# A change to a kernel

A Trainium2 kernel in raw Bass. Each change is traced through the code before it is run; then its result is given, and at the end why.

## The inputs

From the reference program:

~~~python
D_MODEL = 1024
BATCH = 1
SEQ = 512
DEPTH = 2
EPS = 1e-6
DA_HEADS = 8
DA_QK_DIM = 64
DA_V_DIM = 2 * DA_QK_DIM
DA_WIDTH = DA_HEADS * DA_V_DIM
Q_BLOCK = 128
ML_HEADS = 4
ML_QK_DIM = 128
ML_V_DIM = 256
ML_WIDTH = ML_HEADS * ML_V_DIM
ML_CHUNK = 128
CONV_WIDTH = 4
SG_GROUPS = 8
SG_CHUNK = 128
SG_WIDTH = 2 * D_MODEL
SG_GROUP_DIM = SG_WIDTH // SG_GROUPS
EVEN_SIZES = (
    DA_HEADS * 2 * DA_QK_DIM,
    DA_HEADS * 2 * DA_QK_DIM,
    DA_WIDTH,
    DA_WIDTH,
    2 * ML_HEADS * ML_QK_DIM,
    ML_WIDTH,
    ML_HEADS,
    ML_HEADS,
    ML_WIDTH,
    ML_WIDTH,
)
EVEN_IN = sum(EVEN_SIZES)
ODD_SIZES = (SG_WIDTH, SG_WIDTH, SG_WIDTH)
ODD_IN = sum(ODD_SIZES)
DEPTH_2 = 1
N_META = 16
CONV_WIDTH_2 = 3
D_CONV = D_MODEL
CONV_GROUPS = 16
SB_HEAD_DIM = 64
SB_HEADS = 16
D_ATTN = SB_HEADS * SB_HEAD_DIM
N_BRANCH = 2
D_IN = 3 * D_CONV + 3 * D_ATTN + N_BRANCH * D_MODEL
D_FF = 2816
RMS_EPS = 1e-6
_drawn_inputs = setup_inputs
def setup_inputs(seed=0):
    out = dict(first_inputs(seed))
    for name, value in second_inputs(seed + 1).items():
        if name != "x":
            out[name + "_2"] = value
    return out
def setup_inputs(seed=0):
    import zlib
    import numpy as np
    out = dict(_drawn_inputs(seed))
    spreads = {}
    factors = {'l0_b_igate': 64.0,
     'l0_conv_b': 3.16,
     'l0_lambda_q2': 5.565,
     'l0_lambda_k2': 27.493,
     'b_gate_2': 8.0,
     'l0_lambda_q1': 64.0,
     'l0_lambda_k1': 64.0}
    for name, (base, spread) in spreads.items():
        noise = np.random.default_rng([zlib.crc32(name.encode()), seed]).standard_normal(out[name].shape)
        drawn = base * np.exp(spread * noise) if base else spread * noise
        out[name] = __import__('jax').numpy.asarray(drawn.astype(out[name].dtype))
    for name, factor in factors.items():
        out[name] = (out[name] * factor).astype(out[name].dtype)
    return out
~~~

## The kernel

This version passes the check below. Parts that the changes do not touch are left out, as marked.

~~~python
import math
from contextlib import ExitStack
import concourse.bass as bass
from concourse import mybir
ALU = mybir.AluOpType
ACT = mybir.ActivationFunctionType
F32 = mybir.dt.float32
F32R = mybir.dt.float32r
BF16 = mybir.dt.bfloat16
AX_X = mybir.AxisListType.X
P = 128
EPS = 1e-6
# ... lines 13 to 43 left out
):
    _, T, D = x.shape
    KD = D // P
    NT = T // P
# ... lines 48 to 52 left out
    QD = l0_lambda_q1.shape[0]
    HD = D // (2 * QD)
    HM = l0_b_igate.shape[0]
# ... lines 56 to 61 left out
    GROWS = 32 + HM
    MAP = [slice(c * QD, (c + 1) * QD) for c in range(2)]
# ... lines 64 to 88 left out
    for r, rows in enumerate(ROWS):
        at = 0
# ... lines 91 to 95 left out
    with ExitStack() as ctx:
        def sem(name):
            return ctx.enter_context(nc.semaphore(name))
        def sems(stage, names):
            return {n: sem(f"{stage}_{n}") for n in names.split()}
# ... lines 101 to 117 left out
        ones = sb(const, "ones", [P, P])
# ... lines 119 to 161 left out
        A = region(2 * KD * TA * 4)
# ... lines 163 to 189 left out
        r_nm = sb(b_, "r_nm", [GROWS, T], F32R)
        r_iw = sb(b_, "r_iw", [GROWS, T], F32R)
        r_mt = sb(again(A, (2 * KD - 1) * T * 4), "r_mt", [GROWS, T], F32R)
# ... lines 193 to 196 left out
        g_nm = sb(a_, "g_nm", [HM, T])
        g_iw = sb(a_, "g_iw", [HM, T])
        g_mt = sb(a_, "g_mt", [HM, T])
# ... lines 200 to 222 left out
        kl = [sb(r, f"kl{i}", [P, 2, T], F32R) for i, r in enumerate((a_, w_))]
        ysb = sb(again(W, 224352 - 187488), "ysb", [P, T])
        w_ = again(W)
        def turns(*tensors):
            at, ends, made = w_[1], [], []
# ... lines 228 to 291 left out
        s_vt = sb(w_, "s_vt", [P, 2, NT, P])
        s_vm = sb(w_, "s_vm", [2 * NM, NP, P])
        s_vmp = sb(w_, "s_vmp", [P, 2, P])
# ... lines 295 to 306 left out
        s_aT = sb(w_, "s_aT", [P, 2, NT, P])
        s_aTm = sb(w_, "s_aTm", [P, P])
# ... lines 309 to 330 left out
        oo, aux = oa[:, 0:1, :], oa[:, 1:2, :]
# ... lines 332 to 335 left out
        x_in = [sem(f"x_in{t}") for t in range(NT)]
        raw_in = [sem(f"raw_in{s}") for s in range(NSLOT)]
        hi_done = sem("hi_done")
        lo_done = sem("lo_done")
# ... lines 340 to 346 stand in the diff
        DA = sems("diff", "qhi khi qk v vturned vtok tanh zs scores nmax exp probs turned probsT pv square o mean power "
                          "scaled oturned y yhi ylo")
        ML = sems("mlstm", "conv_in conv silu_t qk v vturned vtok kturned ktok rows spread dmask enm products weights "
                           "update state den num tanh_o h square sums mean power diag spread_r tanh_z zs y yhi "
                           "ylo")
        SV = sems("spatial", "loaded masked turned half gelu sums mean power")
        SU = sems("gating", "gelu tanh z scaled mixed y yhi ylo")
        MX = sems("mix", "half q k v b c x g conv vturned vtok z log w a turned probsT pv o ychi yclo pc "
                         "meta_step ahi alo pa mhi mlo")
        GATE_STEP = {name: i + 1 for i, name in enumerate("f log rows weights turned columns".split())}
        LAM_STEP = {name: i + 1 for i, name in enumerate("dots products exp lam".split())}
        META_STEP = {name: i + 1 for i, name in enumerate(
            "even scores logs weights probs turned probsT values out".split())}
        HL = sems("halo", "step")
        SETUP_META = {name: i + 1 for i, name in enumerate("square power scaled turned rounded split".split())}
        HALO_STEP = {name: i + 1 for i, name in enumerate(
            "part kept whole added turned square1 sum1 mean1 power1 square2 sum2 mean2 power2 split".split())}
        FF = sems("ffn", "half u conv gelu y yhi ylo")
# ... lines 365 to 372 left out
        HN, FN = TA // 2, TF // 2
# ... lines 374 to 384 left out
        def column(name, k=0):
            r, at = col[name]
            return cols[r][:, bass.ds(at + k, 1)]
# ... lines 388 to 444 left out
        def _(pool):
            for m in (ident, ident_b, mask_le, mask_lt, mask_ge, mask_meta):
                pool.memset(m[:], 0.0)
            zeros = pool.memset(own_head[:], 1.0)
            zeros.then_inc(S["zeros"], 1)
            pool.wait_ge(S["zeros"], 1)
# ... lines 451 to 463 left out
            pool.affine_select(out=own_head[:, QD:P], in_=own_head[:, QD:P], compare_op=ALU.is_ge, fill=0.0, base=-NM,
                               pattern=[[0, QD]], channel_multiplier=1).then_inc(S["consts"], 1)
            for r in (1, 2):
                for name, src in ROWS[r]:
                    a = col[name][1]
                    pool.dma_start(vrow[a:a + src.shape[0], r, :], src).then_inc(S["rows_in"], 16)
            pool.dma_start(mt[:, :], meta_tokens_2).then_inc(S["meta_in"], 16)
            pool.dma_start(gmeta[:, :], g_pre_mix_2[0].partition_broadcast(NM)).then_inc(S["meta_in"], 16)
# ... lines 472 to 475 left out
            def row_power(ready, n, dst, src, done):
                pool.wait_ge(ready, n)
                rows, width = src.shape
                eps(pool.tensor_scalar(src, src, EPS, None, ALU.add))
                pool.tensor_tensor(dst, src, half[0:rows, 0:width], ALU.pow).then_inc(done, 1)
            def power1(q, t):
                row_power(N["summed"], NT * (q - 1) + t + 1, n_rs[:, t:t + 1], n_ms[:, t:t + 1], N["power1"])
            def power2(q, t):
                row_power(N["squared"], NT * q + t + 1, n_rs[:, NT + t:NT + t + 1], n_ms[:, NT + t:NT + t + 1],
                          N["power2"])
            pool.wait_ge(S["ones"], 1)
# ... lines 487 to 492 stand in the diff
                power(ML["mean"], ML["power"], i + 1)
            for t in range(NT):
                power1(1, t)
                power2(1, t)
# ... lines 497 to 515 left out
            row_power(HL["step"], HALO_STEP["mean1"], hl_rs[:, 0, :], hl_ms[:, 0, :], HL["step"])
            power1(3, 2)
            row_power(HL["step"], HALO_STEP["mean2"], hl_rs[:, 1, :], hl_ms[:, 1, :], HL["step"])
# ... lines 519 to 524 left out
        def _(act):
# ... lines 526 to 553 left out
            def round_row(q, t):
                act.wait_ge(N["turned"], NT * q + t + 1)
# ... lines 556 to 560 left out
            act.wait_ge(S["ones"], 1)
# ... lines 562 to 568 left out
            for j, v in enumerate((l0_lambda_q1, l0_lambda_k1, l0_lambda_q2, l0_lambda_k2)):
                act.dma_start(lamv[:, j, :], v.rearrange("(a d) -> a d", a=1)).then_inc(S["first_in"], 16)
            round_row(0, 2)
            round_row(0, 3)
            for name, src in ROWS[0]:
                a = col[name][1]
                act.dma_start(vrow[a:a + src.shape[0], 0, :], src).then_inc(S["first_in"], 16)
            for j, v in enumerate((l0_b_igate, l0_b_fgate)):
                act.dma_start(bif[:, j:j + 1], v.rearrange("(d a) -> d a", a=1)).then_inc(S["first_in"], 16)
            split(G_0 + 2)
            act.wait_ge(S["meta_in"], 32)
            act.activation(squares0[0:NM, :], mt[:], ACT.Square, scale=D ** -0.5,
                           accum_out=m_ms[:, 0:1]).then_inc(S["meta_step"], 1)
            split(G_0 + AHEAD)
            finished(G_0)
            act.activation(gate[:], pj[0:2 * HM, 0, :], ACT.Copy).then_inc(G["copied"], 1)
            act.wait_ge(G["copied"], 1)
            act.dma_start(gf[:], gate[HM:2 * HM, :]).then_inc(G["moved_f"], 16)
            act.wait_ge(S["meta_step"], SETUP_META["turned"])
            act.activation(x_hi[:, :, 0:NM], rb[:, 0, 0:KD * NM].rearrange("p (k t) -> p k t", k=KD),
                           ACT.Copy).then_inc(S["meta_step"], 1)
            def gate_steps(b):
                if b == 1:
                    act.wait_ge(G["step"], GATE_STEP["f"])
                    link(act.activation(gt[:], gf[:], ACT.Abs))
                    link(act.activation(gt[:], gt[:], ACT.Exp, scale=-1.0))
                    act.activation(gt[:], gt[:], ACT.Ln, bias=1.0).then_inc(G["step"], 1)
                if b == 3:
                    act.wait_ge(G["step"], GATE_STEP["rows"])
# ... lines 598 to 603 left out
                    ins.then_inc(G["step"], 1)
# ... lines 605 to 611 left out
            def square_o(hd):
                act.wait_ge(DA["pv"], (hd + 1) * NT)
                for t in range(NT):
                    at = slice(t * P, (t + 1) * P)
# ... lines 616 to 620 left out
            def head(hd, par, prev=True, prev2=True):
                for b in range(4):
# ... lines 623 to 650 left out
                    if not prev and b == 1:
                        act.wait_ge(S["lam_step"], LAM_STEP["products"])
                        act.activation(lame[:], aux[:, 0, 8:10], ACT.Exp).then_inc(S["lam_step"], 1)
# ... lines 654 to 660 left out
            def taken(b):
                finished(M_0 + b)
                src = pj[:, (M_0 + b) % 2, :]
                if b < 2:
                    act.activation(m_cvin0[:, b, KW - 1:KW - 1 + T], src, ACT.Copy).then_inc(ML["conv_in"], 1)
# ... lines 666 to 699 left out
            act.activation(o_sb[:], oo[:, 0, :], ACT.Copy).then_inc(DA["o"], 1)
# ... lines 701 to 705 left out
            act.activation(m_enm0[:], oo[:, 0, :], ACT.Exp, scale=-1.0).then_inc(ML["enm"], 1)
# ... lines 707 to 724 left out
            def ml_head(hd):
# ... lines 726 to 732 left out
                act.activation(m_cvin[:, 0, KW - 1:KW - 1 + T], bk(0), ACT.Copy).then_inc(ML["conv_in"], 1)
# ... lines 734 to 858 left out
            def weights(pr, d):
                n, j = (d + 1) * P, pr * NT + d
                act.wait_ge(MX["w"], j + 1)
                need(act, MX["turned"], j)
                act.activation(s_am[:], s_e[:, :, 0:NM], ACT.Exp)
                act.activation(s_a[:, :, 0:n], s_e[:, :, NM:NM + n], ACT.Exp).then_inc(MX["a"], 1)
            def take(t, p, par, hf, first, src=None):
# ... lines 866 to 872 left out
                elif t == 2:
# ... lines 874 to 876 left out
                    at = slice(NM + hf * FN, NM + (hf + 1) * FN)
# ... lines 878 to 1054 left out
        def _(pe):
# ... lines 1056 to 1094 left out
            def part(n, dst, hi, lo, tok, done=None, start=True):
                slot, _ = weight_slot(n, 0, 0)
                pe.wait_ge(lo_done, n + NSLOT + 1)
                for k in range(KD):
                    pe.matmul(dst, w_hi[:, slot, k, :], hi[:, k, tok], start=(start and k == 0), stop=False,
                              skip_group_check=True)
                    pe.matmul(dst, w_hi[:, slot, k, :], lo[:, k, tok], start=False, stop=False,
                              skip_group_check=True)
                    ins = pe.matmul(dst, w_lo[:, slot, k, :], hi[:, k, tok], start=False, stop=(k == KD - 1),
                                    skip_group_check=True)
# ... lines 1105 to 1184 left out
            def scores(hd, qt, par):
                j, n = hd * NT + qt, (qt + 1) * P
                q, k, lo, new = qs[par], km[par], kl[par], slice(qt * P, (qt + 1) * P)
# ... lines 1188 to 1190 left out
                for c in range(2):
                    pe.matmul(zz[:, c, 0:n], q[:, c, new], k[:, c, 0:n], start=True, stop=False, skip_group_check=True)
                    pe.matmul(zz[:, c, 0:n], q[:, c, new], lo[:, c, 0:n], start=False, stop=False,
                              skip_group_check=True)
                for c in range(2):
                    ins = pe.matmul(zz[:, c, qt * P:n], ident_b[:], mask_le[:], start=False, stop=True,
                                    skip_group_check=True)
# ... lines 1198 to 1313 left out
            for c in range(NT):
                ins = pe.matmul(zz[:, 0, c * P:(c + 1) * P], ident_b[:], mask_ge[:], start=False, stop=(c == NT - 1),
                                skip_group_check=True)
# ... lines 1317 to 1330 left out
            pe.matmul(tt[:, 0, :], m_sel0[:], r_iw[:], start=True, stop=True).then_inc(ML["spread"], 1)
            pe.wait_ge(DA["o"], HD)
            pe.matmul(oo[:, 0, :], m_sel0[:], r_mt[:], start=True, stop=True).then_inc(ML["spread"], 1)
# ... lines 1334 to 1336 left out
            for c, dst in enumerate((zz, tt, oo)):
                if c == 1:
                    pe.wait_ge(ML["weights"], 2)
# ... lines 1340 to 1358 left out
            for c in range(1, NT):
                ch = slice(c * P, (c + 1) * P)
                ins = pe.matmul(zz[:, 1, ch], m_c0[:, c - 1, P:2 * P], m_qw[:, 0, ch], start=False, stop=(c == NT - 1),
                                skip_group_check=True)
# ... lines 1363 to 1376 left out
            def ml_head(hd):
# ... lines 1378 to 1394 left out
                pe.wait_ge(ML["conv_in"], hd * 2 + 1)
                proj(2)
                pe.wait_ge(ML["rows"], hd + 1)
                pe.matmul(tt[:, 0, :], m_sel[:], r_iw[:], start=True, stop=True).then_inc(ML["spread"], 1)
                pe.matmul(oo[:, 0, :], m_sel[:], r_mt[:], start=True, stop=True).then_inc(ML["spread"], 1)
                pe.matmul(zz[:, 0, :], m_sel[:], r_nm[:], start=True, stop=True)
                for c in range(NT):
                    ins = pe.matmul(zz[:, 0, c * P:(c + 1) * P], ident_b[:], mask_ge[:], start=False, stop=(c == NT - 1),
                                    skip_group_check=True)
                ins.then_inc(ML["spread"], 1)
                pe.wait_ge(ML["conv_in"], hd * 2 + 2)
# ... lines 1406 to 1417 left out
                pe.wait_ge(ML["weights"], hd * 2 + 2)
# ... lines 1419 to 1479 left out
            ins.then_inc(SV["turned"], 1)
            for b, dst in enumerate((oo, aux)):
                ins = pe.matmul(dst[:, 0, :], ones[0:1, :], brow[:, b * NT:(b + 1) * NT, :], start=True, stop=True)
            ins.then_inc(SV["turned"], 1)
# ... lines 1484 to 1510 left out
            def halves(n, it, per, half_done, hi, lo, at, width, free, ready=None, middle=None):
                if ready:
                    for hf in range(2):
                        free(hf)
                    toks = [slice(at + hf * width, at + (hf + 1) * width) for hf in range(2)]
                    abreast(ready, [(n, pj[:, hf, 0:width], hi, lo, toks[hf], tile_done if hf else half_done)
# ... lines 1517 to 1520 left out
                for hf in range(2):
# ... lines 1522 to 1524 left out
                    tok = slice(at + hf * width, at + (hf + 1) * width)
                    dst = pj[:, hf, 0:width]
                    for k in range(KD):
                        pe.matmul(dst, w_hi[:, slot, k, :], hi[:, k, tok], start=(k == 0), stop=False)
                        pe.matmul(dst, w_hi[:, slot, k, :], lo[:, k, tok], start=False, stop=False)
                        ins = pe.matmul(dst, w_lo[:, slot, k, :], hi[:, k, tok], start=False, stop=(k == KD - 1))
                    ins.then_inc(tile_done if hf else half_done, 1)
            def pair_scores(pr, d, par):
# ... lines 1533 to 1535 left out
                rows = [slice(c * QD, (c + 1) * QD) for c in range(2)]
# ... lines 1537 to 1540 left out
                for c, r in enumerate(rows):
                    pe.matmul(zz[:, c, 0:meta + n], s_q[r, par, q0:q0 + P], s_k[r, par, NM - meta:NM + n],
                              start=True, stop=False, skip_group_check=True)
                if d == NT - 2:
                    for c, r in enumerate(rows):
                        pe.matmul(zz[:, c, NM + n:2 * NM + n], s_q[r, par, q0 + P:q0 + 2 * P], s_k[r, par, 0:NM],
                                  start=False, stop=False, skip_group_check=True)
                for c in range(2):
                    ins = pe.matmul(zz[:, c, meta + d * P:meta + n], ident_b[:], mask_lt[:], start=False, stop=True,
                                    skip_group_check=True)
                ins.then_inc(MX["z"], 1)
            def turn_pair(pr, d):
# ... lines 1553 to 1558 left out
                        ins = pe.transpose(tr[:, c, k * P:(k + 1) * P], s_a[:, c, k * P:(k + 1) * P], ident[:])
                ins.then_inc(MX["turned"], 1)
            def pair_values(pr, d, par):
                j, at = pr * NT + d, slice(d * P, (d + 1) * P)
                pe.wait_ge(MX["probsT"], j + 1)
# ... lines 1564 to 1576 stand in the diff
                    if hf:
                        pe.wait_ge(*x_ready(2, NT - 1))
                    for t in range(NSLOT):
                        if hf and t >= 2:
                            pe.wait_ge(MX["q" if t == 2 else "v"], 1)
                        at, width = (0, FN) if t in (1, 2) else (A0, HN)
                        part(P_0 + t, FIRST_BANKS[t][hf][:, 0:width], x_hi, x_lo,
                             slice(at + hf * width, at + (hf + 1) * width), tile_done if hf else MX["half"])
# ... lines 1585 to 1589 left out
            def pair(p, par, prev=True, prev2=True, first=False):
                for t in range(8):
# ... lines 1592 to 1611 left out
                        if t == 0:
                            first_four(turn_v)
                    else:
                        at, width = (0, FN) if t in (1, 2) else (A0, HN)
# ... lines 1616 to 1621 stand in the diff
                            turn_pair(p - 2, NT - 1)
                        if t and prev:
# ... lines 1624 to 1634 stand in the diff
                    if odd:
                        pe.wait_ge(MX["meta_step"], META_STEP["even"])
                    else:
                        pe.wait_ge(MX["vtok"], NP)
                        pe.matmul(aux[0:MA, 0, 0:HS * NM], ident_b[0:MA, 0:MA],
                                  mask_meta[:].unsqueeze(1).to_broadcast([MA, HS, NM]), start=True, stop=True)
                    for hh, p, r in heads[odd::2]:
                        ins = pe.matmul(aux[0:MA, 0, hh * NM:(hh + 1) * NM], s_qm[r, p, :], s_km[r, p, :],
                                        start=False, stop=(hh == HS - 1), skip_group_check=True)
                    ins.then_inc(MX["meta_step"], 1)
                if t == 2:
                    pe.wait_ge(MX["meta_step"], META_STEP["probs"])
# ... lines 1647 to 1649 left out
                    ins.then_inc(MX["meta_step"], 1)
                if t == 3:
                    pe.wait_ge(MX["meta_step"], META_STEP["probsT"])
# ... lines 1653 to 1655 left out
                    ins.then_inc(MX["meta_step"], 1)
# ... lines 1657 to 1660 left out
            def branch(t):
                def free(hf):
                    if t:
                        pe.wait_ge(MX["pc"], 2 * t - 1 + hf)
                    else:
                        pe.wait_ge(MX["g"], 4 * NP - 1 + hf)
# ... lines 1667 to 1672 stand in the diff
            branch(1)
            pair_scores(p, 0, 1)
            pe.wait_ge(MX["meta_step"], META_STEP["weights"])
            turn_pair(p - 1, NT - 1)
            branch(2)
            pair_values(p - 1, NT - 1, 0)
# ... lines 1679 to 1683 left out
            pair_values(p, 0, 1)
            branch(4)
            pair_scores(p, 2, 1)
            pe.wait_ge(MX["meta_step"], META_STEP["out"])
            turn_pair(p, 1)
            branch(5)
            pair_values(p, 1, 1)
# ... lines 1691 to 1694 left out
            pair_values(p, 2, 1)
            def items(n, dst, ks, half_done=None):
                slot, _ = weight_slot(n, 0, 0)
                pe.wait_ge(lo_done, n + NSLOT + 1)
                for k in ks:
                    pe.wait_ge(MX["alo"], k + 1)
                    for hf in range(2):
                        to, tok = dst[:, hf, 0:HN], slice(hf * HN, (hf + 1) * HN)
                        pe.matmul(to, w_hi[:, slot, k, :], a_hi[:, k, tok], start=(k == 0), stop=False,
                                  skip_group_check=True)
                        pe.matmul(to, w_hi[:, slot, k, :], a_lo[:, k, tok], start=False, stop=False,
                                  skip_group_check=True)
                        ins = pe.matmul(to, w_lo[:, slot, k, :], a_hi[:, k, tok], start=False, stop=(k == KD - 1),
                                        skip_group_check=True)
# ... lines 1709 to 1716 left out
            pair_values(p, NT - 1, 1)
# ... lines 1718 to 1727 left out
            def halo(n, pair):
                for j in range(NSLOT):
                    slot, _ = weight_slot(n + j, 0, 0)
                    k = n + j - W_0
                    for nh in range(2):
                        w = slice(nh * (KD // 2), (nh + 1) * (KD // 2))
                        pe.matmul(pair[0:2 * MA, nh, :], mcat[:, k, :], w_hi[:, slot, w, :], start=(j == 0), stop=False,
                                  skip_group_check=True)
                        ins = pe.matmul(pair[0:MA, nh, :], mcat[:, k, 0:MA], w_lo[:, slot, w, :], start=False,
                                        stop=(j == NSLOT - 1), skip_group_check=True)
                ins.then_inc(HL["step"], 1)
# ... lines 1739 to 1743 left out
            def halo_turn():
                pe.wait_ge(N["gained"], 2 * NT + 2)
                pe.wait_ge(HL["step"], HALO_STEP["added"])
                for k in range(KD):
                    ins = pe.matmul(oa[:, 0, 2 * KD * MA + k * MA:2 * KD * MA + (k + 1) * MA],
                                    hl_t[:, k * P:(k + 1) * P], sel8[:], start=True, stop=True, skip_group_check=True)
                ins.then_inc(HL["step"], 1)
            def halo_sum(n):
                pe.wait_ge(HL["step"], HALO_STEP[f"square{n + 1}"])
                pe.matmul(oa[:, 0, n * KD * MA:(n + 1) * KD * MA], ones[:], hl_s[:].rearrange("p k t -> p (k t)"),
                          start=True, stop=True, skip_group_check=True).then_inc(HL["step"], 1)
            def w_turn(t):
                if t == 1:
                    pe.wait_ge(HL["step"], HALO_STEP["mean2"])
                turn_row(3, t)
            def w_free(t):
                if t == 2:
                    pe.wait_ge(MX["pa"], 3 * KD)
                if t == 3:
                    pe.wait_ge(HL["step"], HALO_STEP["kept"])
# ... lines 1764 to 1768 left out
            def first_ups():
                pe.wait_ge(*x_ready(3, 1))
                pe.wait_ge(HL["step"], HALO_STEP["split"])
# ... lines 1772 to 1797 left out
            project(N_0, KF, 4, f_hi, f_lo, n_free, lambda k: pe.wait_ge(FF["ylo"], k + 1), at=lambda k: k % NSLOT)
        @block.vector
        def _(dve):
# ... lines 1801 to 1804 left out
            dve.memset(half[:], -0.5).then_inc(S["ones"], 1)
# ... lines 1806 to 1836 left out
            def diagonals(hi, lo, done):
                link(dve.tensor_copy(rs_hi[:], rstd[:, 0:NT]))
                link(dve.tensor_tensor(rs_lo[:], rstd[:, 0:NT], rs_hi[:].bitcast(F32), ALU.subtract))
                for dst, r in ((hi, rs_hi), (lo, rs_lo)):
# ... lines 1841 to 1854 left out
            dve.wait_ge(S["meta_in"], 32)
            dve.wait_ge(S["meta_step"], SETUP_META["power"])
            dve.scalar_tensor_tensor(xmeta[:], mt[:], m_ms[:, 1:2], gmeta[:], ALU.mult,
                                     ALU.mult).then_inc(S["meta_step"], 1)
            split(G_0 + AHEAD)
            dve.wait_ge(S["turned"], 1)
            for r, n in enumerate(nrows):
                ins = dve.tensor_copy(cols[r][:], tt[:, 0, r * P:r * P + n])
            ins.then_inc(S["copied"], 1)
            for j in range(2):
                link(dve.tensor_tensor(lamp[:, j, :], lamv[:, 2 * j, :], lamv[:, 2 * j + 1, :], ALU.mult))
            dve.tensor_reduce(lamd[:], lamp[:], AX_X, ALU.add).then_inc(S["lam_step"], 1)
            dve.wait_ge(S["copied"], 1)
# ... lines 1868 to 1874 left out
            dve.wait_ge(S["meta_step"], SETUP_META["rounded"])
            raw_meta = rb[:, 0, KD * NM:2 * KD * NM].rearrange("p (k t) -> p k t", k=KD)
            dve.tensor_copy(hmf[:], raw_meta[:, :, A0:NM])
            dve.tensor_tensor(x_lo[:, :, 0:NM], rb[:, 0, 0:KD * NM].rearrange("p (k t) -> p k t", k=KD),
                              x_hi[:, :, 0:NM].bitcast(F32), ALU.subtract).then_inc(S["meta_step"], 1)
            def gate_steps(b):
                if b == 0:
                    dve.wait_ge(G["copied"], 1)
                    dve.tensor_scalar(gi[:], gate[0:HM, :], bif[:, 0:1], None, ALU.add)
                    dve.wait_ge(G["moved_f"], 16)
                    dve.tensor_scalar(gf[:], gf[:], bif[:, 1:2], None, ALU.add).then_inc(G["step"], 1)
                if b == 2:
                    dve.wait_ge(G["step"], GATE_STEP["log"])
# ... lines 1888 to 1894 left out
                    for c in range(NT):
                        ch, end = slice(c * P, (c + 1) * P), slice((c + 1) * P - 1, (c + 1) * P)
                        link(dve.tensor_tensor_scan(gm[:, ch], ga[:, ch], ga[:, ch], mprev[:, c:c + 1], ALU.max, ALU.max))
                        link(dve.tensor_tensor(mprev[:, c + 1:c + 2], gb[:, end], gm[:, end], ALU.add))
# ... lines 1899 to 1905 stand in the diff
                dve.wait_ge(G["step"], GATE_STEP["turned"])
                dve.tensor_copy(acol[:], aux[:, 0, 0:NT * HM].rearrange("p (c m) -> p c m", c=NT))
                dve.tensor_copy(wcol[:], aux[:, 0, NT * HM:2 * NT * HM].rearrange("p (c m) -> p c m",
                                                                                  c=NT)).then_inc(G["step"], 1)
# ... lines 1910 to 1916 left out
            def combine(hd, qt):
# ... lines 1918 to 1922 left out
                need(dve, DA["turned"], j)
                dve.scalar_tensor_tensor(pa[:, 0:n], pr[:, 0, 0:n], linv[:, 0:1], pr[:, 1, 0:n], ALU.mult,
                                         ALU.subtract).then_inc(DA["probs"], 1)
            def copy_turned(hd, qt):
                j = hd * NT + qt
                dve.wait_ge(DA["turned"], j + 1)
                need(dve, DA["pv"], j)
                dve.tensor_copy(paT[:, 0:qt + 1, :].rearrange("p a b -> p (a b)"),
                                tt[:, 0, 0:(qt + 1) * P]).then_inc(DA["probsT"], 1)
            def rest_q(hd, par):
                q = qs[par]
                dve.wait_ge(DA["qhi"], hd + 1)
                for c in range(2):
                    ins = dve.tensor_tensor(q[MAP[1 - c], c, :], pj[MAP[c], D_0 % 2, :], q[MAP[c], c, :].bitcast(F32),
                                            ALU.subtract)
                ins.then_inc(DA["qk"], 1)
            def rest_k(hd, par):
                dve.wait_ge(DA["khi"], hd + 1)
                for c, r in enumerate(MAP):
                    ins = dve.tensor_tensor(kl[par][r, c, :], pj[r, (D_0 + 1) % 2, :], km[par][r, c, :].bitcast(F32),
# ... lines 1943 to 1954 left out
            def copy_o_mean(hd, copied=False):
                dve.wait_ge(DA["square"], hd + 1)
                dve.tensor_scalar(ms[:, 0:NT], o_ms[:], 1.0 / P, EPS, ALU.mult, ALU.add).then_inc(DA["mean"], 1)
                if not copied:
                    dve.tensor_copy(o_sb[:], oo[:, 0, :]).then_inc(DA["o"], 1)
# ... lines 1960 to 1967 left out
            def head(hd, par, prev=True, prev2=True):
                for b in range(4):
# ... lines 1970 to 1985 left out
                    if b == 1:
                        rest_q(hd, par)
                    if b == 2:
                        rest_k(hd, par)
# ... lines 1990 to 1999 stand in the diff
                        output(hd - 2, par)
                    if b == 3 and prev:
                        maxima(hd - 1, NT - 1)
                    if b == 3 and prev2:
                        rest_output(hd - 2)
                    if b == 3:
                        dve.wait_ge(DA["vturned"], hd + 1)
# ... lines 2007 to 2017 stand in the diff
            dve.wait_ge(S["lam_step"], LAM_STEP["lam"])
            head(1, 1, prev2=False)
            with dve.Fori(0, HD // 2 - 1) as i:
                link.loop(i, 2 * 4 * 4)
# ... lines 2022 to 2031 left out
            dve.tensor_tensor(m_sel0[:], ident[0:GROWS, 0:1].to_broadcast([GROWS, P]),
                              ident[0:GROWS, 32:33].to_broadcast([GROWS, P]), ALU.add).then_inc(ML["rows"], 1)
# ... lines 2034 to 2066 left out
            def conv(hd, c):
                blk = hd + c * HM
                dve.wait_ge(ML["conv_in"], hd * 2 + (c + 1))
# ... lines 2070 to 2082 left out
            def ml_weight_inter(hd, spread):
# ... lines 2084 to 2086 left out
                dve.scalar_tensor_tensor(m_qw[:, 0, :], m_qT[:], 0.5 * QSCALE, tt[:, 0, :], ALU.mult,
                                         ALU.mult).then_inc(ML["weights"], 1)
            def ml_weight_inner(hd, kd):
                dve.wait_ge(ML["products"], hd + 1)
                dve.wait_ge(ML["dmask"], hd + 1)
                dve.scalar_tensor_tensor(m_qw[:, 1, :], zz[:, 1, :], 0.25 * QSCALE,
                                         kd[:, 1].rearrange("p a b -> p (a b)"), ALU.mult,
                                         ALU.mult).then_inc(ML["weights"], 1)
# ... lines 2095 to 2130 left out
            def ml_head(hd):
# ... lines 2132 to 2134 left out
                dve.tensor_tensor(m_sel[:], ident[0:GROWS, bass.ds(hd, 1)].to_broadcast([GROWS, P]),
                                  ident[0:GROWS, bass.ds(hd + 32, 1)].to_broadcast([GROWS, P]),
                                  ALU.add).then_inc(ML["rows"], 1)
# ... lines 2138 to 2242 left out
            dve.wait_ge(SV["turned"], 1)
            dve.tensor_copy(wspT[:].rearrange("p g t -> p (g t)"), zz[:].rearrange("p b n -> p (b n)"))
            dve.wait_ge(SV["turned"], 2)
# ... lines 2246 to 2301 left out
            def weights(pr, d, middle=None, late=None):
                n, j = (d + 1) * P, pr * NT + d
                m = NM + n
                dve.wait_ge(MX["log"], j + 1)
                if d == NT - 2:
                    dve.tensor_copy(s_zm[:], zz[:, :, m:m + NM])
                if d < NT - 1:
                    parts = [(s_e[:, :, 0:m], zz[:, :, 0:m])]
                else:
                    parts = [(s_e[:, :, NM:m], zz[:, :, 0:n]), (s_e[:, :, 0:NM], s_zm[:])]
                for e, z in parts:
                    ins = dve.scalar_tensor_tensor(e, z, 0.0, e, ALU.max, ALU.add)
                link(ins)
                if middle:
                    middle()
                for c in range(2):
                    back = s_e[:, c, 0:m][:, ::-1]
                    ins = dve.tensor_tensor_scan(back, back, back, 0.0, ALU.add, ALU.max)
                link(ins)
                if late:
                    late()
                for e, z in parts:
                    ins = dve.tensor_tensor(e, z, e, ALU.subtract)
                ins.then_inc(MX["w"], 1)
            def copy_turned(pr, d):
                j = pr * NT + d
                dve.wait_ge(MX["turned"], j + 1)
                need(dve, MX["pv"], j)
                dve.tensor_copy(s_aTm[0:2 * NM, :], aux[0:2 * NM, 0, 512 - P:512])
                dve.tensor_copy(s_aT[:, :, 0:d + 1, :].rearrange("p c a b -> p c (a b)"),
                                tr[:, :, 0:(d + 1) * P]).then_inc(MX["probsT"], 1)
            def copy_o(pr):
                dve.wait_ge(MX["pv"], pr * NT + NT)
                dve.tensor_copy(oT[:, bass.ds(pr, 1), MA:TA], oo[:, 0:1, :]).then_inc(MX["o"], 1)
# ... lines 2336 to 2339 left out
            def meta_queries(t):
                if t == 1:
                    dve.wait_ge(MX["meta_step"], META_STEP["logs"])
# ... lines 2343 to 2348 left out
                    dve.tensor_tensor(s_me[:], mz, s_me[:], ALU.subtract).then_inc(MX["meta_step"], 1)
                if t == 3:
                    dve.wait_ge(MX["meta_step"], META_STEP["turned"])
                    dve.tensor_copy(s_mT[:], aux[0:2 * NM, 0, 0:NP * MA]).then_inc(MX["meta_step"], 1)
                if t == 4:
                    dve.wait_ge(MX["meta_step"], META_STEP["values"])
                    dve.tensor_copy(oT[:, :, 0:MA], aux[:, 0, 0:NP * MA].rearrange("p (a b) -> p a b",
                                                                                 a=NP)).then_inc(MX["meta_step"], 1)
            def pair(p, par, prev=True, prev2=True, first=False, last=False):
                for t in range(8):
                    if t == 1 and prev2:
# ... lines 2360 to 2366 stand in the diff
                    if t == 2:
                        dve.wait_ge(MX["q"], p * 2 + 1)
                        dve.wait_ge(MX["k"], p * 2 + 1)
                        dve.tensor_copy(s_qm[:, bass.ds(p, 1), :], s_q[:, par:par + 1, 0:MA])
                        dve.tensor_copy(s_km[:, bass.ds(p, 1), :], s_k[:, par:par + 1, 0:NM])
                    if t == 3:
                        dve.wait_ge(MX["vturned"], p + 1)
                        if first:
                            dve.memset(s_vmp[:], 0.0)
                            link(dve.memset(s_aTm[:], 0.0))
                        if prev2:
                            dve.wait_ge(MX["pv"], (p - 1) * NT)
                        dve.tensor_tensor(s_vmp[0:2 * NM, par, :], rb[0:2 * NM, 0, 0:P], own_head[:], ALU.mult)
                        dve.tensor_tensor(s_vm[:, bass.ds(p, 1), :], rb[0:2 * NM, 0:1, 0:P], own_head[:].unsqueeze(1),
# ... lines 2381 to 2387 stand in the diff
                            else:
# ... lines 2389 to 2396 stand in the diff
                        weights(p - 1, t // 2)
                    if t == 6:
                        dve.wait_ge(MX["x"], p * 2 + 2)
                        link(dve.tensor_scalar(cv[:], cx[:, KW2 - 1:KW2 - 1 + TA], column("cw2", p + (KW2 - 1) * KD), None,
                                               ALU.mult))
# ... lines 2402 to 2443 left out
            weights(p, 0)
# ... lines 2445 to 2452 left out
            weights(p, 1)
# ... lines 2454 to 2461 left out
            weights(p, 2)
# ... lines 2463 to 2470 left out
            weights(p, NT - 1, middle=lambda: branch_half(7, 1))
# ... lines 2472 to 2498 left out
            def halo_square(step):
                dve.scalar_tensor_tensor(hl_s[:], hl_y[:], 1.0 / D, hl_y[:], ALU.mult, ALU.mult).then_inc(HL["step"], 1)
            def halo_mean(n):
                dve.wait_ge(HL["step"], HALO_STEP[f"sum{n + 1}"])
                dve.tensor_reduce(hl_ms[:, n, :], oa[:, 0, n * KD * MA:(n + 1) * KD * MA].rearrange(
                    "p (k t) -> p t k", t=MA), AX_X, ALU.add).then_inc(HL["step"], 1)
            def halo_part():
                dve.wait_ge(HL["step"], HALO_STEP["part"])
                dve.tensor_copy(hl_t[:], tr[0:2 * MA].rearrange("p b n -> p (b n)")).then_inc(HL["step"], 1)
            def halo_whole():
                dve.wait_ge(HL["step"], HALO_STEP["whole"])
                dve.tensor_tensor(hl_t[:], hl_t[:], zz[0:2 * MA].rearrange("p b n -> p (b n)"),
                                  ALU.add).then_inc(HL["step"], 1)
            def halo_turned():
                dve.wait_ge(HL["step"], HALO_STEP["turned"])
# ... lines 2514 to 2516 left out
            def halo_residual():
                dve.wait_ge(HL["step"], HALO_STEP["power1"])
# ... lines 2519 to 2522 left out
            def halo_split():
                dve.wait_ge(HL["step"], HALO_STEP["power2"])
# ... lines 2525 to 2528 left out
                dve.tensor_tensor(x_lo[:, :, A0:NM], hl_g[:], x_hi[:, :, A0:NM].bitcast(F32),
                                  ALU.subtract).then_inc(HL["step"], 1)
# ... lines 2531 to 2642 left out
~~~

## The check

Each version is built for the chip and then run in the instruction-level simulator with its race detector on. The run must end, and the outputs must be finite and agree with the reference within bounds. A version can fail by a data race, a semaphore race, a deadlock, NaN or inf, wrong values, a read of memory that it has not written, or a refusal by the build. The simulator fills memory that was never written with NaN and refuses most reads of bytes that still belong to an earlier tile.

## Change 1, to the kernel above

~~~diff
--- before.py
+++ after.py
@@ -340,7 +340,7 @@
         tile_done = sem("tile_done")
         act_chain = sem("act_chain")
         dve_chain = sem("dve_chain")
-        S = sems("setup", "rows_in first_in meta_in zeros consts ones turned copied lam_step meta_step")
+        S = sems("setup", "rows_in first_in meta_in zeros consts ones turned copied lam_step meta_step blank")
         N = sems("norm", "done summed power1 gained residual squared power2 scaled turned rounded split eps")
         gains_in = [sem(f"gains_in{q}") for q in range(5)]
         G = sems("gates", "copied moved_f step")
@@ -487,6 +487,12 @@
             for t in range(NT):
                 power2(0, t)
             row_power(S["meta_step"], SETUP_META["square"], m_ms[:, 1:2], m_ms[:, 0:1], S["meta_step"])
+            for lo in kl:
+                for c in range(2):
+                    pool.memset(lo[MAP[1 - c], c, :].bitcast(F32), 0.0)
+            for r in (r_iw, r_mt, r_nm):
+                ins = pool.memset(r[:].bitcast(F32), 0.0)
+            ins.then_inc(S["blank"], 1)
             with pool.Fori(0, HD) as i:
                 power(DA["mean"], DA["power"], i + 1)
             with pool.Fori(0, HM) as i:
@@ -1564,13 +1570,13 @@
                 if d == 0:
                     pe.wait_ge(MX["vtok"], pr + 1)
                     need(pe, MX["o"], pr)
+                pe.matmul(oo[:, 0, at], s_vmp[:, par, :], s_aTm[:], start=True, stop=False, skip_group_check=True)
                 for k in range(d + 1):
                     for c in range(2):
                         r = slice(c * QD, (c + 1) * QD)
-                        pe.matmul(oo[r, 0, at], s_vt[:, par, k, r], s_aT[:, c, k, :], start=(k == 0), stop=False,
-                                  skip_group_check=True)
-                pe.matmul(oo[:, 0, at], s_vmp[:, par, :], s_aTm[:], start=False, stop=True,
-                          skip_group_check=True).then_inc(MX["pv"], 1)
+                        ins = pe.matmul(oo[r, 0, at], s_vt[:, par, k, r], s_aT[:, c, k, :], start=False, stop=(k == d),
+                                        skip_group_check=True)
+                ins.then_inc(MX["pv"], 1)
             def first_four(turn_v):
                 pe.wait_ge(*x_ready(2, 1))
                 for hf in range(2):
@@ -1616,6 +1622,10 @@
                         halves(P_0 + t, p, 8, MX["half"], x_hi, x_lo, at, width, free,
                                middle=turn_v if t == 3 else None)
                     if t % 2 == 0:
+                        if t < 4 and prev2:
+                            pair_values(p - 2, NT - 2 + t // 2, par)
+                        if t >= 4 and prev:
+                            pair_values(p - 1, t // 2 - 2, 1 - par)
                         if prev:
                             pair_scores(p - 1, t // 2, 1 - par)
                         if t == 0 and prev2:
@@ -1624,11 +1634,6 @@
                             if t == 4:
                                 pe.wait_ge(MX["vtok"], p + 1)
                             turn_pair(p - 1, t // 2 - 1)
-                    else:
-                        if t == 1 and prev2:
-                            pair_values(p - 2, NT - 1, par)
-                        if t > 1 and prev:
-                            pair_values(p - 1, t // 2 - 1, 1 - par)
             def meta_queries(t, odd=None):
                 heads = [(hh, hh // 2, slice(hh % 2 * QD, (hh % 2 + 1) * QD)) for hh in range(HS)]
                 if t == 0:
@@ -1667,6 +1672,7 @@
                 ready = None if t else (lambda k: pe.wait_ge(MX["yclo"], k + 1))
                 halves(C_0 + t, 0, 0, MX["half"], c_hi, c_lo, 0, HN, free, ready=ready)
             p = NP - 1
+            pair_values(p - 1, NT - 2, 0)
             meta_queries(0, 0)
             branch(0)
             meta_queries(0, 1)
@@ -1899,7 +1905,6 @@
                     dve.tensor_scalar(g_nm[:], gm[:], -1.0, None, ALU.mult)
                     dve.tensor_tensor(g_mt[:], gb[:], gm[:], ALU.add).then_inc(G["step"], 1)
             def gate_rows(r, row):
-                link(dve.memset(r[:].bitcast(F32), 0.0))
                 link(dve.tensor_copy(r[0:HM, :], row[:]))
                 link(dve.tensor_tensor(r[32:GROWS, :], row[:], r[0:HM, :].bitcast(F32), ALU.subtract))
             def gate_columns():
@@ -1990,10 +1995,9 @@
                     split(D_0 + b + AHEAD, hd, 4)
                     if not prev:
                         gate_steps(b)
-                    if b < 3 and prev and not prev2:
-                        if b == 0:
-                            dve.wait_ge(G["step"], GATE_STEP["weights"])
-                        gate_rows(*((r_iw, g_iw), (r_mt, g_mt), (r_nm, g_nm))[b])
+                    if b == 0 and prev and not prev2:
+                        dve.wait_ge(G["step"], GATE_STEP["weights"])
+                        gate_rows(r_iw, g_iw)
                     if b == 2 and prev2:
                         copy_o_mean(hd - 2)
                     if b == 3 and prev2:
@@ -2007,11 +2011,11 @@
                         if prev2:
                             dve.wait_ge(DA["pv"], (hd - 1) * NT)
                         dve.tensor_copy(vtok[:, par].rearrange("p a b -> p (a b)"), aux[:, 0, :]).then_inc(DA["vtok"], 1)
-            for lo in kl:
-                for c in range(2):
-                    ins = dve.memset(lo[MAP[1 - c], c, :].bitcast(F32), 0.0)
-            link(ins)
+            dve.wait_ge(S["blank"], 1)
             head(0, 0, prev=False, prev2=False)
+            dve.wait_ge(G["step"], GATE_STEP["rows"])
+            gate_rows(r_mt, g_mt)
+            gate_rows(r_nm, g_nm)
             dve.wait_ge(S["lam_step"], LAM_STEP["exp"])
             dve.scalar_tensor_tensor(lam[:], lame[:, 0:1], LAM_INIT, lame[:, 1:2], ALU.add,
                                      ALU.subtract).then_inc(S["lam_step"], 1)
@@ -2360,7 +2364,7 @@
                         copy_turned(p - 2, NT - 1)
                     if t > 1 and t % 2 and prev:
                         copy_turned(p - 1, t // 2 - 1)
-                    if t == 2 and prev2:
+                    if t == 3 and prev2:
                         copy_o(p - 2)
                     if not first or t:
                         split(P_0 + t + AHEAD, p, 8)
@@ -2381,7 +2385,7 @@
                                           ALU.mult)
                         dve.tensor_copy(s_vt[:, par].rearrange("p a b -> p (a b)"), aux[:, 0, :]).then_inc(MX["vtok"], 1)
                     if t == 5:
-                        for hf in range(2):
+                        def conv_in(hf):
                             dve.wait_ge(MX["c"], p * 2 + (hf + 1))
                             if hf == 0:
                                 dve.wait_ge(MX["half"], p * 8 + 6)
@@ -2389,8 +2393,11 @@
                                 finished(P_0 + 5, p, 8)
                             dve.tensor_tensor(cx[:, KW2 - 1 + hf * HN:KW2 - 1 + (hf + 1) * HN], cc[:, HALF[hf]],
                                               pj[:, hf, 0:HN], ALU.mult).then_inc(MX["x"], 1)
-                            if prev and hf == 0:
-                                weights(p - 1, t // 2)
+                        conv_in(0)
+                        if prev:
+                            weights(p - 1, t // 2, late=lambda: conv_in(1))
+                        else:
+                            conv_in(1)
                     elif t == 7 and last:
                         weights(p - 1, NT - 1, middle=rest_conv, late=lambda: branch_gates(0))
                     elif t % 2 and prev:
~~~

### Trace

1. The hunks in order.
 - `S` gains the semaphore `blank`.
 - Pool, after the meta `row_power`, zeroes the idle halves of `kl[0]` and `kl[1]`, then `r_iw`, `r_mt`, `r_nm` (36 partitions each), and increments `blank`.
 - `pair_values`: the `s_vmp`/`s_aTm` matmul comes first with `start=True`; the half matmuls accumulate, and the last carries `pv`. Bank `oo`.
 - PE `pair`: values move from odd trips to the next even trip, before the scores.
 - PE tail: a new `pair_values(p - 1, NT - 2, 0)`.
 - `gate_rows` loses its memset.
 - DVE `head`: only `r_iw` is filled in head 1.
 - DVE: `kl` memsets give way to a wait on `blank`; `r_mt` and `r_nm` are filled after head 0.
 - DVE `pair`: `copy_o` moves from t=2 to t=3.
 - DVE t=5: `conv_in(1)` runs as `late` inside `weights(p - 1, 2)`.

2. Semaphore budget. The printed names come to about 151 with `blank`, and a few may stand in unseen lines. The Trainium skill gives 256 on the core, of which some are reserved, so one more likely fits.

3. Pool memsets. An fp32 view, SBUF only, starts at partitions 0 or 64: legal on Pool. Does one increment on `r_nm` cover the earlier memsets, which touch partitions 64 to 127? Each Q7 core takes instructions in its own order, and by the Trainium skill's GPSIMD page an instruction completes only when all eight cores are done, idle cores sending a dummy request. So `ins.then_inc(S["blank"], 1)` covers them all.

4. Can Pool stall there? Its last wait on another engine is `meta_step` ≥ 1, raised by ACT's `squares0[0:NM, :]` activation after two DMAs. DVE needs `SETUP_META["power"]`, which Pool raises before the memsets. Nothing that Pool needs lies behind `dve.wait_ge(S["blank"], 1)`. No cycle.

5. Do the new readers find the zeros? `rest_k` writes `kl[par][r, c, :]` on the other halves, after `blank`; PE `scores` follows DVE's `qk` chain. `gate_rows` writes rows 0:4 and 32:36 after `blank`; rows 4:32 keep Pool's zeros. The PE spread matmuls wait for `ML["rows"]`, which DVE raises much later. The chain Pool → DVE → PE is complete.

6. Do the earlier memsets hit live bytes? `r_mt` sits in `again(A, (2 * KD - 1) * T * 4)`, that is bytes 30720 to 32768 of `A`; `kl[0]` and `kl[1]` sit in `a_` and `w_`, the two others in `b_`. Pool now writes after `power2(0, t)` for all t and after the meta square, while DVE may still split norm 0 and scale the meta rows, and PE turn them. Squares for norm 0 and for the meta rows are finished, since Pool waited for both. Whether a scaled or turned row shares those bytes depends on the allocations of lines 119 to 222, which are left out. This stays an open risk; no printed line shows an overlap.

7. Gate rows early. DVE waits for `GATE_STEP["rows"]` = 3, raised by the second of its own two writes, `g_mt`; `g_nm` precedes it. ACT can raise 4 only after 3, so the wait has one meaning. `r_iw` still waits for 4, `g_iw` being ACT's. `r_mt` and `r_nm` need nothing from step 4 in the printed lines. The removed `link` in `gate_rows` ordered a DVE memset that no longer exists. `link.loop(i, 2 * 4 * 4)` covers heads inside the Fori, and `gate_rows` runs only outside it, so the loop's link count is unchanged.

8. Accumulation in `oo`. The first matmul writes all 128 partitions of columns `at` with `start`, clearing the bank's bits and setting those of `at`. Each `oo[r, 0, at]` matmul, r = 0:64 or 64:128, then finds its bits set and adds. For d=1 the new start clears the bits of d=0, whose sum is already complete; the data stay. So no partial sum is overwritten. Both halves end at k=d, and matmuls complete in program order, so `pv` on c=1 covers c=0. `s_aTm` rows above 2·NM and `s_vmp` were zeroed under `first`, before the first values.

9. PE trips. Pair 1: t=0 scores(0,0); t=2 scores(0,1), turn(0,0); t=4 values(0,0), scores(0,2), turn(0,1); t=6 values(0,1), scores(0,3), turn(0,2). Pair 2: t=0 values(0,2), scores(1,0), turn(0,3); t=2 values(0,3), scores(1,1), turn(1,0). Each (pr, d) appears once, and parities are `par` for p−2 and `1 - par` for p−1. At the end, p=7: the added call gives values(6,2) with parity 0, and (6,3) follows after `branch(2)`. Complete.

10. Do the waits still meet? DVE t=1 `copy_turned(p-2, 3)` needs `pv` ≥ 4(p−2)+3: values(p−2,2) at PE t=0, ahead of turn(p−2,3). DVE t=3 `copy_turned(p-1, 0)` needs `pv` ≥ 4(p−1): values(p−2,3) at PE t=2, ahead of turn(p−1,0). DVE t=5 needs values(p−1,0), at PE t=4 ahead of turn(p−1,1). Each values call needs a `probsT` raised one DVE trip before. The single `s_aT` buffer is therefore neither overwritten early nor waited for in a circle.

11. `copy_o(p-2)` at t=3 needs `pv` ≥ 4(p−1), the count `copy_turned(p-1, 0)` has just needed in that trip, so no new stall for the weight splits. With the old t=2 position PE t=2 would have been needed one DVE trip earlier. PE t=4 values(p−1,0) has `need(pe, MX["o"], pr)` with pr = p−1, which this copy meets; `oo` is not overwritten while it is read. The `s_vmp`/`s_vt` refill at t=3 waits for `pv` ≥ (p−1)·NT, past the last reader.

12. `aux` and `tr`. turn(p−1,1) still follows `vtok` ≥ p+1. Values wait for `probsT` before the next turn in every even trip, so the turned bank has been copied. `turn_v` is left out, but its place relative to turn(p−1,0) is unchanged. In the tail, values(6,2) has waited for its copy from `aux` before `meta_queries(0, 0)` writes there.

13. t=5. `conv_in(1)` now precedes `w` for (p−1,2). It needs the end of projection 5 and `c` = 2p+2. PE reaches t=5 after turn(p−1,1), which needs the `w` of DVE t=3, not this one; turn(p−1,2) is at t=6. A cycle needs ACT to run its `weights(p-1, 2)` before taking the second half of `c`; `c` is projection 4, issued before scores(p−1,2). ACT's pair loop is left out, so that order cannot be shown. The writes to `cx` do not touch `s_e`, and the scans are linked before `late`. With no previous pair `conv_in(1)` runs directly. DVE t=6 waits for `x` = 2p+2, both raised by then.

14. Weighing. No printed line gives a fault. The riskiest access is Pool's early zeroing of reused regions: its readers are closed by `dve.wait_ge(S["blank"], 1)`, its earlier occupants only in part. A race there ranks first among possible failures, then a stall through ACT's order at t=5. The reordered values are covered by `probsT`, `pv` and `o`. The forecast is a pass.

Verdict before the run: it passes the check (chance of passing: 70 in 100).

### Result

The version passed the check. It also gave the right result on a Trainium2 chip.

## Why change 1 passed

A near version failed with a data race:

~~~text
RaceCondition: Single-core race (core 0)
READ(g_mt_119) without proper synchronization with prior op WRITE(g_mt_119) which is DVE instruction #58, but this READ is only synchronized with DVE instructions through #56.
Prior Instruction I-12552 : DVE TensorTensor out=[dt.float32@g_mt_119_set:[[512, 4], [1, 512]]] in=[dt.float32@gb_123_set:[[512, 4], [1, 512]], dt.float32@gm_125_set:[[512, 4], [1, 512]]] op=AluOpType.add  update:S[gates_step]++1
Current Instruction I-12557 : DVE TensorCopy out=[dt.float32r@r_mt_113_set:[[512, 4], [1, 512]]] in=[dt.float32@g_mt_119_set:[[512, 4], [1, 512]]]  update:S[dve_chain]++1
~~~

From that version to this one:

~~~diff
--- before.py
+++ after.py
@@ -2014,4 +2014,5 @@
             dve.wait_ge(S["blank"], 1)
             head(0, 0, prev=False, prev2=False)
+            dve.wait_ge(G["step"], GATE_STEP["rows"])
             gate_rows(r_mt, g_mt)
             gate_rows(r_nm, g_nm)
~~~

The easiest place to break was the early fill of `r_mt` and `r_nm`. In head 0, `gate_steps` writes `g_nm` and then `g_mt`, the latter with `.then_inc(G["step"], 1)`. DVE then reads both in `gate_rows`. What keeps this right is `dve.wait_ge(G["step"], GATE_STEP["rows"])`, where `rows` is 3 and the third increment is DVE's own, on `g_mt`.

The near version lacked only that line. Its message names I-12552, the DVE add that writes `g_mt` and updates `S[gates_step]`, and I-12557, the copy into `r_mt`. That read was synchronized only through DVE instruction #56, while the write is #58.

The rule comes from the message and from the Trainium skill's VectorE page: program order on DVE does not make a same-engine read-after-write safe; a semaphore wait does. The old fill in head 1 was protected by the wait for `GATE_STEP["weights"]`, which is 4 and which ACT raises only after 3. Moving two of the fills ahead of that wait needed a wait of their own. `r_iw` keeps the old one.

The trace in hindsight. The forecast was right. Step 7 decided it: it counted `rows` as 3 and tied it to the second write, `g_mt`, with `g_nm` before it. It did not say that without the wait DVE's own read would race, and step 14 ranked Pool's zeroing as the riskiest access instead. Step 6 (occupants of `A`, `a_`, `w_`) and step 13 (ACT's order, and `c` as projection 4) rested on left-out lines; step 12 did so for `turn_v`. The pass settles the overlap and stall doubts of steps 6 and 13 for the simulator, and the correct chip run adds that no harm showed there.

To carry over. When a fill on VectorE is moved closer to the VectorE instruction that writes its source, check that a semaphore wait that covers that write, or an explicit drain, still stands between that write and the read, since the wait left behind may have been the only ordering.
